# A change to a kernel

A Trainium2 kernel in raw Bass for eight cores. Each change is traced through the code before it is run; then its result is given, and at the end why.

## The inputs

From the reference program:

~~~python
D_MODEL = 1024
BATCH = 2
SEQ = 8192
DEPTH = 2
N_MIXERS = 2
CONV_WIDTH = 31
POOL_WINDOWS = (2, 4, 8, 16)
N_POOL_GROUPS = len(POOL_WINDOWS)
POOL_GROUP_DIM = D_MODEL // N_POOL_GROUPS
D_FF = ((8 * D_MODEL // 3 + 255) // 256) * 256
N_ADA = 6
EPS = 1e-6
N_CONV_LAYERS = (DEPTH + 1) // 2
N_POOL_LAYERS = DEPTH // 2
def setup_inputs(seed: int = 0) -> dict:
    key = jax.random.key(seed)
    ks = iter(jax.random.split(key, 32))
    D, F = D_MODEL, D_FF
    nrm = lambda shape, s: jax.random.normal(next(ks), shape, jnp.float32) * s
    return {
        "x": nrm((BATCH, SEQ, D), 1.0),
        "c": nrm((BATCH, D), 1.0),
        "ada_w": nrm((DEPTH, D, N_ADA * D), 0.5 * D ** -0.5),
        "ada_b": nrm((DEPTH, N_ADA * D), 0.01),
        "norm_mix_g": 1.0 + nrm((DEPTH, D), 0.02),
        "norm_ffn_g": 1.0 + nrm((DEPTH, D), 0.02),
        "conv_w1": nrm((N_CONV_LAYERS, D, 2 * D), D ** -0.5),
        "conv_b1": nrm((N_CONV_LAYERS, 2 * D), 0.01),
        "conv_wdw": nrm((N_CONV_LAYERS, CONV_WIDTH, D), CONV_WIDTH ** -0.5),
        "conv_bdw": nrm((N_CONV_LAYERS, D), 0.01),
        "conv_ln_g": 1.0 + nrm((N_CONV_LAYERS, D), 0.02),
        "conv_ln_b": nrm((N_CONV_LAYERS, D), 0.01),
        "conv_w2": nrm((N_CONV_LAYERS, D, D), D ** -0.5),
        "conv_b2": nrm((N_CONV_LAYERS, D), 0.01),
        "pool_w": nrm((N_POOL_LAYERS, N_POOL_GROUPS, POOL_GROUP_DIM, POOL_GROUP_DIM), POOL_GROUP_DIM ** -0.5),
        "pool_ls": 1.0 + nrm((N_POOL_LAYERS, D), 0.02),
        "ffn_w_gate": nrm((DEPTH, D, F), D ** -0.5),
        "ffn_w_up": nrm((DEPTH, D, F), D ** -0.5),
        "ffn_w_down": nrm((DEPTH, F, D), F ** -0.5),
        "final_g": 1.0 + nrm((D,), 0.02),
    }
~~~

## The kernel

This version passes the check below. Parts that the changes do not touch are left out, as marked.

~~~python
import numpy as np
import contextlib
import concourse.bass as bass
import concourse.mybir as mybir
from concourse.bass_utils import run_bass_kernel_spmd
F32 = mybir.dt.float32
BF16 = mybir.dt.bfloat16
U8 = mybir.dt.uint8
AF = mybir.ActivationFunctionType
ALU = mybir.AluOpType
DSIZE = {F32: 4, BF16: 2, U8: 1}
D = 1024
NCH = 8
# ... lines 14 to 23 left out
NTL = len(TB0)
TILES = list(range(NTL))
SKIP = {"a1": 0, "a3": 4, "f0": 4, "pm": 4, "f1": 6, "fin": 6}
# ... lines 27 to 29 left out
PIECES = [(0, 4), (4, 4), (8, 4), (12, 4), (16, 3), (19, 3)]
NP = len(PIECES)
# ... lines 32 to 46 left out
class Ev:
    def __init__(self, sem, keys, step=1):
        self.sem = sem
        self.at = {k: step * (i + 1) for i, k in enumerate(keys)}
# ... lines 51 to 55 left out
def spread(groups, steps):
    out, s = [], 0
    for g in range(groups):
        k = -(-(steps - s) // (groups - g))
        out.append(list(range(s, s + k)))
        s += k
    return out
PE_LEN = {"mods": 5, "bw": 5, "st": 8, "pw1": 16, "conv": 3, "pw2": 8, "g": 8, "u": 8, "dn": 4, "q": 3, "mix": 5}
CHAIN_LEN = {"st": 0, "rt": 32, "rc": 8, "sc": 5, "ln": 7, "q": 9, "mix": 8, "sq": 3, "xb": 3, "y": 4, "mods": 6}
def weave(base, *tracks):
    out = []
    for n, (t, lo, hi) in enumerate([(base, 0, 1)] + list(tracks)):
        w = [(PE_LEN if n == 0 else CHAIN_LEN).get(s[0], 0) for s in t]
        total, at = max(1, sum(w)), 0
        for s, v in zip(t, w):
            out.append((lo + (hi - lo) * (at + (v / 2 if n == 0 else 0)) / total, n, s))
            at += v
    return [s for _, _, s in sorted(out, key=lambda v: v[:2])]
def sq(k, j):
    return [("sq", k, j, c) for c in range(NCH)]
def norm(k, j):
    return [("st", k, j), ("rt", k, j), ("rc", k, j)] + [("sc", k, j, c) for c in range(NCH)]
def lnorm(j):
    return [("st", "a3", j), ("rt", "a3", j), ("rc", "a3", j)] + [("ln", j, c) for c in range(NCH)]
def with_squares(steps, k, j):
    out = []
    for c, s in enumerate(steps):
        out += [s] + ([("sq", k, j, c - 1)] if c else [])
    return out + [("sq", k, j, NCH - 1)]
def ffn_unit(unit, before, k=None):
    dn = [("dn",) + before + (do,) for do in range(NCH)] if before else []
    dn = with_squares(dn, k, before[2]) if k else dn
    if not unit:
        return dn
    out = []
    for fi, share in enumerate(spread(PIECES[unit[1]][1], len(dn))):
        out += [("g",) + unit + (fi,), ("u",) + unit + (fi,)] + [dn[i] for i in share]
    return out
def first_order():
    out = sq("a1", 0) + [("st", "a1", 0), ("rt", "a1", 0), ("rc", "a1", 0), ("mods", 2), ("mods", 3), ("der", 0, "mix")]
    out += [("sc", "a1", 0, c) for c in range(NCH)]
    for j in TILES:
        steps = [("pw1", oc, j) for oc in range(4)]
        for oc in range(4 if j == 0 else 0):
            steps.insert(2 * oc + 1, ("mask", oc))
        if j == 0:
            nxt = sq("a1", 1) + norm("a1", 1)
            steps = [("mods", 0), ("mods", 1), ("der", 0, "sh"), ("bw", 0)] + steps[:4] + [("bw", 1)] + steps[4:]
            out += steps[:8] + nxt[:9] + steps[8:11] + nxt[9:11] + steps[11:] + nxt[11:]
        elif j + 1 < NTL:
            nxt = sq("a1", j + 1) + norm("a1", j + 1)
            out += nxt[:8] + steps[:1] + nxt[8:11] + steps[1:2] + nxt[11:14] + steps[2:3] + nxt[14:17] + steps[3:] + nxt[17:]
        else:
            out += steps
    base = [(oc, j) for oc in range(4, NCH) for j in TILES]
    after = {i: [] for i in range(len(base))}
    for c, at in enumerate(((1, 2), (3, 4), (5, 6), (8, 9), (10, 11), (13, 14), (18, 19))):
        for g in range(NG):
            after[at[g // 4]].append(("conv", c, g))
    for c, at in ((2, 3), (3, 5), (4, 7), (5, 10), (6, 12), (7, 15)):
        for q in range(4):
            after[at + q // 2].append(("cm", c, q))
    for i in range(4, 9):
        after[1 + 4 * (i - 4)] += [("mods", i), ("ada", i + 1)]
    after[5].append(("der", 0, "gm"))
    for i, t in enumerate([("xb", j, c) for j in TILES for c in range(NCH)]):
        after[8 + i // 4].append(t)
    out += [("cm", c, q) for c in range(2) for q in range(4)]
    for i, (oc, j) in enumerate(base):
        out += [("bw", oc // 2)] if j == 0 and oc % 2 == 0 else []
        out += [("pw1", oc, j)] + ([("mask", oc)] if j == 0 else []) + after[i]
# ... lines 127 to 134 stand in the diff
            out += norm("f0", k - 2)[:2]
            tracks.append((norm("f0", k - 2)[2:], 0, 0.45))
        if k < NTL:
            tracks.append((lnorm(k), 0.3 if k > 1 else 0, 0.95))
        if k + 1 < NTL:
            tracks.append((sq("a3", k + 1), 0.6, 1))
# ... lines 141 to 187 stand in the diff
            last = before[:2] == (1, NP - 1)
            fin = []
            if p == NP - 1 and j >= 2:
                out += norm("fin", j - 2)[:2]
                fin = [("rc", "fin", j - 2)] + [("y", j - 2, c) for c in range(NCH)]
            out += weave(ffn_unit((1, p, j), before, "fin" if last else None), (fin, 0, 1))
            if j == 0 and p + 2 < NP and p > 0:
                out.append(("wt", 1, p + 2))
            before = (1, p, j)
    j = NTL - 2
    out += norm("fin", j)[:2] + weave(ffn_unit(None, before, "fin"),
                                      ([("rc", "fin", j)] + [("y", j, c) for c in range(NCH)], 0, 1))
    j = NTL - 1
    return out + norm("fin", j)[:3] + [("y", j, c) for c in range(NCH)]
def build_nc():
    nc = bass.Bass("TRN2", target_bir_lowering=False)
    x_d = nc.dram_tensor("x", [128, NCH, NT], F32, kind="ExternalInput").ap()
    pv_d = nc.dram_tensor("pv", [128, NPV], F32, kind="ExternalInput").ap()
    adaw_d = nc.dram_tensor("adaw", [2, N_ADA_BLK, 128, NCH * ADA_BLK], F32, kind="ExternalInput").ap()
    w1_d = nc.dram_tensor("w1", [4, 128, NCH * 512], F32, kind="ExternalInput").ap()
    wv_d = nc.dram_tensor("wv", [128, NCH * TAP * PH], F32, kind="ExternalInput").ap()
    w2_d = nc.dram_tensor("w2", [128, NCH * D], F32, kind="ExternalInput").ap()
    wg_d = nc.dram_tensor("wg", [2, 128, NCH * FF], F32, kind="ExternalInput").ap()
    wu_d = nc.dram_tensor("wu", [2, 128, NCH * FF], F32, kind="ExternalInput").ap()
    wd_d = nc.dram_tensor("wd", [2, 128, NFC * D], F32, kind="ExternalInput").ap()
    pw_d = nc.dram_tensor("pw", [128, 4 * 2 * 256], F32, kind="ExternalInput").ap()
    band_d = nc.dram_tensor("band", [128, 4 * BANDC], F32, kind="ExternalInput").ap()
    y_d = nc.dram_tensor("y", [128, NCH, TOK], F32, kind="ExternalOutput").ap()
    with contextlib.ExitStack() as st:
        SB_BYTES = 212480
        sb = st.enter_context(nc.sbuf_tensor("sb", [128, SB_BYTES], U8))
        ps = st.enter_context(nc.psum_tensor("ps", [128, 4096], F32))
        cur = [0]
        def carve(nbytes):
            a = cur[0]
            cur[0] = a + (nbytes + 63) // 64 * 64
            assert cur[0] <= SB_BYTES, ("SBUF overflow", cur[0])
            return a
        def view(off, shape, dt):
            n = int(np.prod(shape)) * DSIZE[dt]
            a = sb[:, off:off + n].bitcast(dt)
            if len(shape) == 2:
                a = a.rearrange("p (a b) -> p a b", a=shape[0])
            elif len(shape) == 3:
                a = a.rearrange("p (a b c) -> p a b c", a=shape[0], b=shape[1])
            return a
        def cols(buf, n):
            return buf[:, :n].rearrange("p (s b) -> p s b", s=PH)
        X = view(carve(NCH * NT * 4), [NCH, NT], F32)
        UV_off = carve(NCH * NT * 2)
        UV = view(UV_off, [NCH, PH, NB], BF16)
        PVS = view(carve(NPV * 4), [NPV], F32)
        MOD = view(carve(2 * 48 * 4), [2, 48], F32)
        DER = view(carve(2 * 6 * 8 * 4), [2, 6, 8], F32)
        CACT = view(carve(8 * 2), [8], BF16)
        CSIL = view(carve(8 * 4), [8], F32)
        SHB = view(carve(8 * 2), [8], BF16)
        B1E = view(carve(16 * 4), [16], F32)
        EQ = view(carve(16 * 2), [16], BF16)
        ONESD = view(carve(128 * 2), [128], BF16)
        EPSB = view(carve(4), [1], F32)
        RS = [view(carve(NMAX * 4), [NMAX], F32) for _ in range(2)]
        TB = [view(carve(NMAX * 4), [NMAX], F32) for _ in range(2)]
        SG = [view(carve(NMAX * 4), [NMAX], F32) for _ in range(2)]
        SLOT = 3 * NCH * NF * 128 * 2
        SQ_BYTES = NCH * 416 * 2
        HA_off = carve(NCH * NT * 2)
        HA = view(HA_off, [NCH, NT], BF16)
        SQF = view(HA_off + SLOT, [NCH, 416], BF16)
        MEAN = view(HA_off + SLOT + SQ_BYTES, [416], F32)
        R_off = carve(2 * SLOT + 320)
        W1_off = [R_off, R_off + NCH * 512 * 2, UV_off + 6 * NT * 2, R_off + NCH * 512 * 2]
        W1 = [view(o, [NCH, 512], BF16) for o in W1_off]
        W2 = view(R_off, [NCH, D], BF16)
        SQA = view(R_off + NCH * D * 2, [NCH, 416], BF16)
        CM_off = R_off + NCH * D * 2
        CM = [view(CM_off + i * TAP * 256, [TAP, 16, PH], BF16) for i in range(2)]
        UP_off = CM_off + 2 * TAP * 256
        UP = [view(UP_off + i * NG * NB * 2, [NG, NB], BF16) for i in range(3)]
        SQ1 = view(UP_off + NG * NB * 2, [NCH, NMAX], BF16)
        assert UP_off + 3 * NG * NB * 2 <= R_off + 2 * SLOT + 320
        slot_off = [HA_off, R_off + SLOT, R_off]
        ring = []
        for b in slot_off:
# ... lines 272 to 278 stand in the diff
        SQP = view(P_off + 4096 + 3520 + 5 * D * 2, [NCH, 416], BF16)
        assert 4 * BANDC * 2 <= 3520 and 4096 + 3520 + 5 * D * 2 + SQ_BYTES <= SLOT
        ADA_off = carve(NCH * ADA_BLK * 2)
        ADA = view(ADA_off, [NCH, ADA_BLK], BF16)
        ADA4 = [view(o, [NCH, ADA_BLK], BF16) for o in (UV_off + 4 * NT * 2, ADA_off, HA_off, HA_off + NCH * ADA_BLK * 2)]
        HM = view(ADA_off, [NCH, 416], BF16)
        Z_off = carve(2 * NF * 416 * 2)
        Z = [view(Z_off + i * NF * 416 * 2, [NF, 416], BF16) for i in range(2)]
        WV = view(Z_off, [NCH * TAP, PH], BF16)
        PSB = [ps[:, b * 512:(b + 1) * 512] for b in range(8)]
        def pv(name, i=0, n=1):
            return PVS[:, PV[name] + i: PV[name] + i + n]
        def mod_vec(L, v):
            return MOD[:, L, v * 8:(v + 1) * 8]
        def xv(k, j, c):
            t = X[:, c, PH * TB0[j]:PH * (TB0[j] + TNB[j])].rearrange("p (s b) -> p s b", s=PH)
            return t[:, :, TNB[j] - blocks(k, j)[1]:]
        def uv(k, j, c):
            b0, nb = blocks(k, j)
            return UV[:, c, :, b0:b0 + nb]
        ALL = order()
        def of(*kinds):
            return [s for s in ALL if s[0] in kinds]
        PAIR = of("pw1", "g")
        PAIR_I = {s: i for i, s in enumerate(PAIR)}
        OUT = of("conv", "pw2", "dn", "mix")
        OUT_I = {s: i for i, s in enumerate(OUT)}
        ONE = [s for s in ALL if s[0] in ("mods", "bw") or s[:2] == ("st", "a3") or s[0] == "q" and s[3] == 0]
        ONE_I = {s: i for i, s in enumerate(ONE)}
        ZERO = [s for s in ALL if s[0] == "st" or s[0] == "q" and s[3] == 1]
        ZERO_I = {s: i for i, s in enumerate(ZERO)}
        TBS = [s for s in of("sc", "ln") if s[1] != "a1"]
        TBS_I = {s: i for i, s in enumerate(TBS)}
        STS = of("st")
        UNITS = []
        for s in of("g"):
            if s[1:4] not in UNITS:
# ... lines 316 to 321 stand in the diff
        d_x = [sem("d_x%d" % j) for j in TILES]
        d_ada4 = [sem("d_ada4_%d" % i) for i in range(4)]
        d_ada = sem("d_ada")
        d_wv = sem("d_wv")
        d_w1 = [sem("d_w1_%d" % i) for i in range(4)]
        d_w2 = [sem("d_w2_%d" % i) for i in range(2)]
        d_pw = sem("d_pw")
        d_up = [sem("d_up%d" % i) for i in range(3)]
        d_v = [sem("d_v%d" % i) for i in range(3)]
        d_rg = [[sem("d_r%s%d" % (k, i)) for i in range(3)] for k in "gud"]
        d_y = sem("d_y")
        pe_mod = Ev(sem("pe_mod"), of("mods"))
        pe_bw = Ev(sem("pe_bw"), of("bw"))
        pe_stat = Ev(sem("pe_stat"), STS)
        pe_pw1 = Ev(sem("pe_pw1"), of("pw1"))
        pe_g = Ev(sem("pe_g"), of("g"))
        pe_u = Ev(sem("pe_u"), of("u"))
        pe_out = Ev(sem("pe_out"), OUT)
        pe_q = Ev(sem("pe_q"), of("q"))
        act_csil = Ev(sem("act_csil"), [0])
        act_sq = Ev(sem("act_sq"), of("sq"))
        act_mean = Ev(sem("act_mean"), TILES)
        act_rt = Ev(sem("act_rt"), of("rt"))
        act_tb = Ev(sem("act_tb"), TBS)
        act_sg = Ev(sem("act_sg"), PAIR)
        act_v = Ev(sem("act_v"), of("conv"))
        act_xb = Ev(sem("act_xb"), of("xb"))
        act_q = Ev(sem("act_q"), of("q"))
        dve_const = Ev(sem("dve_const"), range(4))
        dve_mod = Ev(sem("dve_mod"), of("mods"))
        dve_b1 = Ev(sem("dve_b1"), of("bw"))
        dve_h = Ev(sem("dve_h"), [s for s in of("sc") if s[1] == "a1"])
        dve_der = Ev(sem("dve_der"), [(L, w) for _, L, k in of("der") for w in ((k, "gm2") if k == "gm" else (k,))])
        dve_var = Ev(sem("dve_var"), [(j, i) for j in TILES for i in range(2)])
        dve_rs = Ev(sem("dve_rs"), of("rc"))
        dve_cen = Ev(sem("dve_cen"), of("ln"))
        dve_tb = Ev(sem("dve_tb"), TBS)
        dve_u = Ev(sem("dve_u"), of("pw1"))
        dve_mask = Ev(sem("dve_mask"), of("mask"))
        dve_cm = Ev(sem("dve_cm"), of("cm"))
        dve_x = Ev(sem("dve_x"), of("pw2", "dn", "mix"))
# ... lines 363 to 371 stand in the diff
            return RS[1] if k in ("a3", "pm") else RS[0]
        def last_use(k, j):
            return {"a3": ("ln", j, NCH - 1), "fin": ("y", j, NCH - 1)}.get(k, ("sc", k, j, NCH - 1))
        def b1_col(oc, gate):
            return B1E[:, 4 * (oc // 2) + 2 * gate + oc % 2:][:, :1]
        def pair_banks(s):
            i = PAIR_I[("g",) + s[1:] if s[0] == "u" else s] % 2
            return PSB[2 + 2 * i], PSB[3 + 2 * i]
        def out_bank(s):
            return PSB[6 + OUT_I[s] % 2]
        def part(j, i):
            if i < 0:
                return 0, PH * 2, Q[0]
            return (PH * 2 if j == 0 else 0) + i * PH * QB[j], PH * QB[j], Q[(1 + 4 * j + i) % 5]
        def band_own(j, i, g, lo=0):
            rows = PH * QB[j]
            o = 0 if j else PH * 13 + PH * 12 * (0 if i else 1 + lo)
            return BAND[:rows, g, o:o + rows]
        def band_past(j, i, g):
            o = PH * (13 + 3 * 12) + 16 * (2 if (j, i) == (0, 0) else 1 if j == 0 or (j, i) == (1, 0) else 0)
            return BAND[:part(*past(j, i))[1], g, o:o + 16]
        def past(j, i):
            return (j, i - 1) if i or j == 0 else (j - 1, 3)
        with nc.Block() as block:
            @block.sync
            def _(e):
                def up_load(c):
                    e.wait_ge(dve_u.sem, dve_u.at["pw1", c, NTL - 1])
                    e.wait_ge(dve_mask.sem, dve_mask.at["mask", c])
                    if c == 0:
                        e.wait_ge(pe_stat.sem, pe_stat.at["st", "a1", NTL - 1])
                    if c >= 3:
                        e.wait_ge(d_v[c % 3], 16 * NG * (c // 3))
                    for g in range(NG):
                        e.dma_start(out=UP[c % 3][:, g, :],
                                    in_=UV[16 * g:16 * (g + 1), c].rearrange("p s b -> p (s b)")).then_inc(d_up[c % 3], 16)
                def v_store(c):
                    for g in range(NG):
                        e.wait_ge(act_v.sem, act_v.at["conv", c, g])
                        if g == 0:
                            e.wait_ge(d_up[c % 3], 16 * NG * (c // 3 + 1))
                        e.dma_start(out=UV[16 * g:16 * (g + 1), c, :, 4:NB], in_=UP[c % 3][:, g, 4:NB]).then_inc(d_v[c % 3], 16)
                e.dma_start(out=PVS, in_=pv_d).then_inc(d_pv, 16)
                for j in TILES:
# ... lines 416 to 419 left out
                    a, b = PH * TB0[j], PH * (TB0[j] + TNB[j])
                    e.dma_start(out=X[:, :, a:b], in_=x_d[:, :, a:b]).then_inc(d_x[j], 16)
                up_load(0)
                for c in range(1, NCH):
                    up_load(c)
                    v_store(c - 1)
                v_store(NCH - 1)
                for j in TILES:
                    b0, nb = blocks("fin", j)
                    a = PH * (b0 - HB)
                    if j in (0, NTL - 1):
                        for c in range(NCH):
                            e.wait_ge(dve_y.sem, dve_y.at["y", j, c])
                            e.dma_start(out=y_d[:, c, a:a + PH * nb].rearrange("p (s b) -> p s b", s=PH),
                                        in_=xv("fin", j, c)).then_inc(d_y, 16)
                    else:
                        e.wait_ge(dve_y.sem, dve_y.at["y", j, NCH - 1])
                        e.dma_start(out=y_d[:, :, a:a + PH * nb], in_=X[:, :, PH * b0:PH * (b0 + nb)]).then_inc(d_y, 16)
                e.wait_ge(d_y, 16 * (NTL - 2 + 2 * NCH))
            @block.gpsimd
            def _(e):
                def ada(i):
                    L, b = divmod(i, N_ADA_BLK)
                    src = adaw_d[L, b].rearrange("p (k c) -> p k c", k=NCH)
                    if i < 4:
                        e.dma_start(out=ADA4[i], in_=src).then_inc(d_ada4[i], 16)
                        return
                    if i == 4:
                        e.wait_ge(pe_mod.sem, pe_mod.at["mods", 1])
                    else:
                        e.wait_ge(pe_mod.sem, pe_mod.at["mods", i - 1])
                    e.dma_start(out=ADA, in_=src).then_inc(d_ada, 16)
                def w1(b):
                    if b == 3:
                        e.wait_ge(pe_pw1.sem, pe_pw1.at["pw1", 3, NTL - 1])
                    e.dma_start(out=W1[b], in_=w1_d[b].rearrange("p (k c) -> p k c", k=NCH)).then_inc(d_w1[b], 16)
                def w2(h):
                    e.wait_ge(pe_pw1.sem, pe_pw1.at["pw1", 7 if h else 1, NTL - 1])
                    if h == 1:
                        e.wait_ge(d_v[(NCH - 1) % 3], 16 * NG * ((NCH - 1) // 3 + 1))
                    a = NCH // 2
                    e.dma_start(out=W2[:, a * h:a * (h + 1), :],
                                in_=w2_d[:, a * h * D:a * (h + 1) * D].rearrange("p (k c) -> p k c", k=a)).then_inc(d_w2[h], 16)
# ... lines 463 to 469 stand in the diff
                    elif r == 1:
                        for c in range(NCH - 3, NCH):
                            e.wait_ge(d_v[c % 3], 16 * NG * (c // 3 + 1))
                        e.wait_ge(pe_out.sem, pe_out.at["conv", NCH - 1, NG - 1])
# ... lines 474 to 484 stand in the diff
                    e.dma_start(out=u[:, :, :nf * 128],
                                in_=wu_d[L, :, off:off + NCH * nf * 128].rearrange("p (k c) -> p k c", k=NCH)).then_inc(d_rg[1][s], 16)
                    e.dma_start(out=d[:, :nf, :],
                                in_=wd_d[L, :, f0 * D:(f0 + nf) * D].rearrange("p (f c) -> p f c", f=nf)).then_inc(d_rg[2][s], 16)
                ada(2)
                ada(3)
                e.wait_ge(d_x[0], 16)
                w1(0)
                ada(0)
                ada(1)
                e.wait_ge(d_x[1], 16)
                w1(1)
                e.wait_ge(d_x[NTL - 1], 16)
                e.dma_start(out=WV, in_=wv_d.rearrange("p (a r) -> p a r", r=PH)).then_inc(d_wv, 16)
                w1(2)
                ada(4)
                w1(3)
                w2(0)
                for s in ALL:
                    if s[0] == "ada":
                        ada(s[1])
                    elif s[0] == "w2":
                        w2(s[1])
# ... lines 508 to 514 stand in the diff
            def _(e):
                def out_free(s):
                    i = OUT_I[s]
                    if i >= 2:
                        t = OUT[i - 2]
                        if t[0] == "conv":
                            e.wait_ge(act_v.sem, act_v.at[t])
                        else:
                            e.wait_ge(dve_x.sem, dve_x.at[t])
                def pair_free(s):
                    i = PAIR_I[s]
                    if i >= 2:
                        t = PAIR[i - 2]
                        if t[0] == "pw1":
                            e.wait_ge(dve_u.sem, dve_u.at[t])
                        else:
                            e.wait_ge(dve_z.sem, dve_z.at[("u",) + t[1:]])
                def one_free(s):
                    i = ONE_I[s]
                    if i:
                        t = ONE[i - 1]
                        if t[0] == "mods":
                            e.wait_ge(dve_mod.sem, dve_mod.at[t])
                        elif t[0] == "bw":
                            e.wait_ge(dve_b1.sem, dve_b1.at[t])
                        elif t[0] == "q":
                            e.wait_ge(act_q.sem, act_q.at[t])
                        else:
                            e.wait_ge(dve_var.sem, dve_var.at[t[2], 1])
                def zero_free(s):
                    i = ZERO_I[s]
                    if i:
                        t = ZERO[i - 1]
                        if t[0] == "q":
                            e.wait_ge(act_q.sem, act_q.at[t])
                        elif t[1] == "a3":
                            e.wait_ge(act_mean.sem, act_mean.at[t[2]])
                        else:
                            e.wait_ge(act_rt.sem, act_rt.at[("rt",) + t[1:]])
                def mods(s):
                    i = s[1]
                    if i < 4:
                        e.wait_ge(d_ada4[i], 16)
# ... lines 558 to 577 left out
                def stat(s):
# ... lines 579 to 583 left out
                    if k == "a3":
                        one_free(s)
                        for c in range(NCH):
                            e.wait_ge(act_sq.sem, act_sq.at["sq", k, j, c])
                            e.matmul(cols(PSB[0], n), ONESD, uv(k, j, c), start=c == 0, stop=c == NCH - 1)
                    bank = PSB[1] if k == "a3" else PSB[0]
                    for c in range(NCH):
                        e.wait_ge(act_sq.sem, act_sq.at["sq", k, j, c])
# ... lines 592 to 612 left out
                def conv(s):
# ... lines 614 to 622 left out
                    m.then_inc(pe_out.sem, 1)
                def pw2(s):
# ... lines 625 to 635 left out
                    m.then_inc(pe_out.sem, 1)
                def gate(s):
# ... lines 638 to 641 left out
                    if j == 0 and fi == 0:
                        e.wait_ge(d_rg[0][slot_of(L, p)], ring_need(L, p))
                    for kc in range(NCH):
                        if p == 0 and fi == 0:
                            e.wait_ge(act_tb.sem, act_tb.at["sc", k, j, kc])
                        m = e.matmul(cols(pair_banks(s)[0], n), ring[slot_of(L, p)][0][:, kc, fi * 128:(fi + 1) * 128],
                                     uv(k, j, kc), start=kc == 0, stop=kc == NCH - 1)
                    m.then_inc(pe_g.sem, 1)
                def up(s):
# ... lines 651 to 653 left out
                    if j == 0 and fi == 0:
                        e.wait_ge(d_rg[1][slot_of(L, p)], ring_need(L, p))
                    for kc in range(NCH):
                        m = e.matmul(cols(pair_banks(s)[1], n), ring[slot_of(L, p)][1][:, kc, fi * 128:(fi + 1) * 128],
                                     uv(k, j, kc), start=kc == 0, stop=kc == NCH - 1)
                    m.then_inc(pe_u.sem, 1)
                def down(s):
# ... lines 661 to 663 left out
                    if j == 0 and do == 0:
                        e.wait_ge(d_rg[2][slot_of(L, p)], ring_need(L, p))
                    out_free(s)
                    z = Z[UNIT_I[L, p, j] % 2]
                    for fi in range(nf):
                        if do == 0:
                            e.wait_ge(dve_z.sem, dve_z.at["u", L, p, j, fi])
                        m = e.matmul(out_bank(s)[:, :n], ring[slot_of(L, p)][2][:, fi, do * 128:(do + 1) * 128], z[:, fi, :n],
                                     start=fi == 0, stop=fi == nf - 1)
                    m.then_inc(pe_out.sem, 1)
                def q(s):
# ... lines 675 to 682 left out
                    for g in (2 * h, 2 * h + 1):
                        for kc in range(2):
                            if i <= 0:
                                e.wait_ge(act_tb.sem, act_tb.at["sc", "pm", j, 2 * g + kc])
# ... lines 687 to 689 left out
                def mix(s):
                    _, j, co = s
                    n = ncols("f1", j)
                    g = co // 2
                    out_free(s)
                    bank = cols(out_bank(s), n)
                    for i in range(4):
                        if co % 4 == 0:
                            e.wait_ge(act_q.sem, act_q.at["q", j, i, co // 4])
# ... lines 699 to 701 left out
                        for lo in range(2 if twice else 1):
                            e.matmul(bank[:, :, b0:b0 + QB[j]], own[:rows, co * 128:(co + 1) * 128],
                                     band_own(j, i, g, lo).rearrange("p (s b) -> p s b", s=PH), start=lo == 0, stop=False)
                        _, rows, old = part(*past(j, i))
                        m = e.matmul(bank[:, :, b0:b0 + 2], old[:rows, co * 128:(co + 1) * 128],
                                     band_past(j, i, g).rearrange("p (s b) -> p s b", s=PH), start=False, stop=True)
                    m.then_inc(pe_out.sem, 1)
                for s in ALL:
                    if s[0] == "mods":
                        mods(s)
                    elif s[0] == "bw":
                        shift_bias(s)
                    elif s[0] == "st":
                        stat(s)
                    elif s[0] == "pw1":
                        pw1(s)
                    elif s[0] == "conv":
                        conv(s)
                    elif s[0] == "pw2":
                        pw2(s)
                    elif s[0] == "g":
                        gate(s)
                    elif s[0] == "u":
                        up(s)
                    elif s[0] == "dn":
                        down(s)
                    elif s[0] == "q":
                        q(s)
                    elif s[0] == "mix":
                        mix(s)
            @block.scalar
            def _(e):
                def square(s):
                    _, k, j, c = s
                    n = ncols(k, j)
                    if c == 0:
                        same = [t for t in STS if sq_buf(t[1]) is sq_buf(k)]
                        i = same.index(("st", k, j))
                        if i:
                            e.wait_ge(pe_stat.sem, pe_stat.at[same[i - 1]])
                        if k == "a1":
                            e.wait_ge(d_x[j], 16)
                        if k == "a3" and j == 0:
                            e.wait_ge(pe_out.sem, pe_out.at["conv", NCH - 1, NG - 1])
# ... lines 746 to 752 stand in the diff
                        e.wait_ge(dve_x.sem, dve_x.at["pw2", j, c])
                    if k == "pm":
                        e.wait_ge(dve_x.sem, dve_x.at["dn", 0, NP - 1, j, c])
                    if k == "f1":
                        e.wait_ge(dve_x.sem, dve_x.at["mix", j, c])
                    if k == "fin":
                        e.wait_ge(dve_x.sem, dve_x.at["dn", 1, NP - 1, j, c])
                    src = uv(k, j, c) if k == "a3" else xv(k, j, c)
                    e.activation(cols(sq_buf(k)[:, c], n), src, AF.Square).then_inc(act_sq.sem, 1)
                def root(s):
                    _, k, j = s
                    n = ncols(k, j)
                    rs = rs_buf(k)
                    same = [t for t in of("rt") if rs_buf(t[1]) is rs]
                    i = same.index(s)
                    e.wait_ge(pe_stat.sem, pe_stat.at["st", k, j])
                    if i:
                        t = last_use(*same[i - 1][1:])
                        if t[0] == "y":
                            e.wait_ge(dve_y.sem, dve_y.at[t])
                        elif t[1] == "a1":
                            e.wait_ge(dve_h.sem, dve_h.at[t])
                        else:
                            e.wait_ge(dve_tb.sem, dve_tb.at[t])
                    if k == "a3":
                        e.copy(MEAN[:, :n], PSB[0][:, :n]).then_inc(act_mean.sem, 1)
                        e.wait_ge(dve_var.sem, dve_var.at[j, 1])
                        e.activation(rs[:, :n], rs[:, :n], AF.Sqrt, bias=EPSB[:, 0:1]).then_inc(act_rt.sem, 1)
                    else:
                        e.activation(rs[:, :n], PSB[0][:, :n], AF.Sqrt, bias=EPSB[:, 0:1]).then_inc(act_rt.sem, 1)
                def normed(s):
                    _, k, j, c = s
                    n = ncols(k, j)
                    L = 1 if k in ("pm", "f1") else 0
                    mix = k == "pm"
                    gm = DER[:, L, 0 if mix else 3, :]
                    sh = mod_vec(L, 0 if mix else 3)
                    e.wait_ge(dve_tb.sem, dve_tb.at[s])
                    src = cols(TB[TBS_I[s] % 2], n)
                    dst = uv(k, j, c)
                    if k == "pm":
                        if c == 0 and j:
                            e.wait_ge(pe_q.sem, pe_q.at["q", j - 1, 3, 1])
                        a = 0
                        if j == 0:
                            a = PH * 2
                            e.activation(cols(HM[:, c], a), src[:, :, 0:2], AF.Identity, bias=sh[:, c:c + 1],
                                         scale=gm[:, c:c + 1])
# ... lines 801 to 803 left out
                    e.activation(dst, src, AF.Identity, bias=sh[:, c:c + 1], scale=gm[:, c:c + 1]).then_inc(act_tb.sem, 1)
                def ln(s):
                    _, j, c = s
                    n = ncols("a3", j)
                    e.wait_ge(dve_tb.sem, dve_tb.at[s])
                    e.activation(uv("a3", j, c), cols(TB[TBS_I[s] % 2], n), AF.Silu, bias=pv("lnb", c),
# ... lines 810 to 832 left out
                def conv(s):
                    _, c, g = s
                    n = NB - 4
                    e.wait_ge(pe_out.sem, pe_out.at[s])
# ... lines 837 to 844 left out
                def q(s):
# ... lines 846 to 848 left out
                    if j:
                        e.wait_ge(pe_out.sem, pe_out.at["mix", j - 1, NCH - 1])
# ... lines 851 to 854 left out
                for s in ALL:
                    if s[0] == "sq":
# ... lines 857 to 859 left out
                    elif s[0] == "sc" and s in TBS_I:
                        if s == ("sc", "f0", 0, 0):
                            e.wait_ge(dve_der.sem, dve_der.at[0, "ffn"])
                        if s == ("sc", "pm", 0, 0):
                            e.wait_ge(dve_der.sem, dve_der.at[1, "gf"])
# ... lines 865 to 878 left out
            def _(e):
# ... lines 880 to 884 left out
                def derive(s):
                    _, L, which = s
                    b = {"sh": 1, "mix": 3, "gm": 5, "ffn": 9, "gf": 11}[which]
                    e.wait_ge(dve_mod.sem, dve_mod.at["mods", L * N_ADA_BLK + b])
                    if which == "sh":
                        e.tensor_copy(SHB, mod_vec(0, 0)).then_inc(dve_der.sem, 1)
                    elif which == "mix":
                        e.scalar_tensor_tensor(DER[:, L, 0, :], mod_vec(L, 1), 1.0, pv("nmg", L * 8, 8), ALU.add,
                                               ALU.mult).then_inc(dve_der.sem, 1)
                    elif which == "gm":
                        e.tensor_scalar(DER[:, L, 1, :], mod_vec(L, 2), 1.0, None, ALU.add).then_inc(dve_der.sem, 1)
                        e.wait_ge(dve_der.sem, dve_der.at[L, "gm"])
                        e.tensor_tensor(DER[:, L, 2, :], DER[:, L, 1, :], pv("b2" if L == 0 else "pls", 0, 8),
                                        ALU.mult).then_inc(dve_der.sem, 1)
                    elif which == "ffn":
# ... lines 900 to 907 left out
                def recip(s):
# ... lines 909 to 911 left out
                    if k == "a3":
# ... lines 913 to 935 left out
                def modulated(s):
# ... lines 937 to 939 left out
                    if c == 0:
                        e.wait_ge(dve_rs.sem, dve_rs.at["rc", k, j])
                        if j == 0:
                            e.wait_ge(dve_der.sem, dve_der.at[0, "mix"])
                    e.scalar_tensor_tensor(cols(HA[:, c, a:a + n], n), xv(k, j, c), DER[:, 0, 0, c:c + 1], cols(rs_buf(k), n),
                                           ALU.mult, ALU.mult).then_inc(dve_h.sem, 1)
                def ln(s):
                    _, j, c = s
                    n = ncols("a3", j)
                    if c == 0:
                        e.wait_ge(dve_rs.sem, dve_rs.at["rc", "a3", j])
                    tb = tb_free(s)
                    e.tensor_tensor(cols(tb, n), uv("a3", j, c), cols(MEAN, n), ALU.subtract).then_inc(dve_cen.sem, 1)
                    e.wait_ge(dve_cen.sem, dve_cen.at[s])
                    e.tensor_tensor(tb[:, :n], tb[:, :n], rs_buf("a3")[:, :n], ALU.mult).then_inc(dve_tb.sem, 1)
# ... lines 955 to 964 left out
                def conv_matrices(s):
# ... lines 966 to 969 left out
                    if c >= 2:
                        e.wait_ge(pe_out.sem, pe_out.at["conv", c - 2, NG - 1])
# ... lines 972 to 987 left out
                def update(s, k, j, c, gate):
                    n = ncols(k, j)
                    e.wait_ge(pe_out.sem, pe_out.at[s])
                    e.scalar_tensor_tensor(xv(k, j, c), cols(out_bank(s), n), gate, xv(k, j, c), ALU.mult,
                                           ALU.add).then_inc(dve_x.sem, 1)
                def final(s):
# ... lines 994 to 997 left out
                    e.wait_ge(act_sq.sem, act_sq.at["sq", "fin", j, c])
# ... lines 999 to 1006 left out
                for s in ALL:
                    if s[0] == "mods":
# ... lines 1009 to 1011 left out
                    elif s[0] == "der":
# ... lines 1013 to 1027 left out
                    elif s[0] == "pw2":
                        if s[2] == 0:
                            e.wait_ge(dve_der.sem, dve_der.at[0, "gm"])
# ... lines 1031 to 1034 left out
                    elif s[0] == "dn":
                        _, L, p, j, do = s
                        if j == 0 and do == 0 and p == 0:
                            e.wait_ge(dve_der.sem, dve_der.at[L, "gf"])
                        update(s, "f%d" % L, j, do, DER[:, L, 4, do:do + 1])
                    elif s[0] == "mix":
                        if s[2] == 0:
                            e.wait_ge(dve_der.sem, dve_der.at[1, "gm2"])
                        update(s, "f1", s[1], s[2], DER[:, 1, 2, s[2]:s[2] + 1])
# ... lines 1044 to 1067 left out
def prepare_inputs(x, c, ada_w, ada_b, norm_mix_g, norm_ffn_g, conv_w1, conv_b1, conv_wdw, conv_bdw,
# ... lines 1069 to 1072 left out
    B, S, _ = x.shape
# ... lines 1074 to 1079 left out
    for b in range(4):
        pick = np.concatenate([np.arange((2 * b) * 128, (2 * b + 2) * 128),
                               D + np.arange((2 * b) * 128, (2 * b + 2) * 128)])
        parts.append(_kmajor(w1[:, pick]).reshape(128, -1))
# ... lines 1084 to 1096 left out
    def piece_major(w):
        parts = []
        for (f0, nf) in PIECES:
            parts.append(_kmajor(w[:, f0 * 128:(f0 + nf) * 128]).reshape(128, -1))
# ... lines 1101 to 1107 left out
    for start in (False, True):
        bl = np.zeros((128, 4, BANDC), f)
        for g, w in enumerate(POOL_W):
# ... lines 1111 to 1117 left out
        bands.append(bl.reshape(128, -1))
    in_maps = []
    for core in range(n_cores):
# ... lines 1121 to 1129 left out
        xl = np.concatenate([xp[TB0[j]:TB0[j] + TNB[j]].transpose(3, 2, 1, 0).reshape(128, NCH, -1) for j in TILES], axis=2)
# ... lines 1131 to 1149 left out
        in_maps.append({"x": xl, "pv": pvv, "adaw": adaw, "w1": w1l, "wv": wv, "w2": w2l, "wg": wgl, "wu": wul,
                        "wd": wdl, "pw": pwl, "band": bands[1 if k == 0 else 0]})
    return in_maps
def untile(y):
    out = np.empty((TOK // PH, PH, D), np.float32)
    for j in TILES:
# ... lines 1156 to 1159 left out
def assemble(results, B, S):
    per_seq = S // TOK
    out = np.empty((B, S, D), np.float32)
    for core, r in enumerate(results):
# ... lines 1164 to 1168 left out
def kernel(**inputs):
    x = inputs["x"]
    B, S, _ = x.shape
# ... lines 1172 to 1176 left out
~~~

## The check

Each version is built for the chip and then run in the instruction-level simulator with its race detector on. The run must end, and the outputs must be finite and agree with the reference within bounds. A version can fail by a data race, a semaphore race, a deadlock, NaN or inf, wrong values, a read of memory that it has not written, or a refusal by the build. The simulator fills memory that was never written with NaN and refuses most reads of bytes that still belong to an earlier tile. The race detector takes semaphore waits and drains, with what follows from them, as order. Queue order serves between TensorE's matmuls and transposes, except in the row-tile case below; on another engine it does not order a compute instruction's write after an earlier compute instruction's read, whatever the distance. It also counts as data races, when nothing orders them, two engines on one PSUM bank and 32-partition quadrant, reads included; two matmuls from different row tiles of one tiling mode into one bank and quadrant; and two Pool instructions in which different Q7 cores both read or both write the same 16 partitions, the cores being counted from each operand's start partition. A wait on an engine's compute instruction covers its earlier compute instructions. Most reads of SBUF or PSUM bytes last written under another tensor's name are refused, padding included.

## Change 1, to the kernel above

~~~diff
--- before.py
+++ after.py
@@ -127,8 +127,8 @@
     return out + [("conv", NCH - 1, g) for g in range(NG)]
 def order():
     out = first_order()
-    out += sq("a3", 0) + [("mods", 9), ("der", 0, "ffn"), ("ada", 10), ("w2", 1), ("wt", 0, 0)]
-    units = [(0, 0, j) for j in TILES]
+    out += sq("a3", 0) + [("mods", 9), ("der", 0, "ffn"), ("ada", 10), ("w2", 1), ("wt", 0, 0), ("wt", 0, 1)]
+    before = None
     for k in range(NTL + 3):
         tracks = []
         if 2 <= k < NTL + 2:
@@ -141,47 +141,58 @@
         if k in (2, 4):
             n = 9 + k // 2
             out += [("mods", n), ("ada", n + 1)] + ([("der", 0, "gf")] if k == 4 else [])
-        if k == 4:
-            tracks.append(([("wt", 0, 1)], 0, 1))
         if k == NTL + 1:
             tracks.append(([("wt", 0, 2)], 0, 1))
         pw2 = with_squares([("pw2", k - 1, do) for do in range(NCH)], "f0", k - 1) if 1 <= k <= NTL else []
-        u = ffn_unit(units[k - 3], units[k - 4] if k >= 4 else None) if k >= 3 else []
+        u = []
+        for p in range(2 if k >= 3 else 0):
+            u += ffn_unit((0, p, k - 3), before)
+            before = (0, p, k - 3)
         base = weave(u, (pw2, 0.1, 1)) if u else pw2
         out += weave(base, *tracks) if base else [s for t in tracks for s in t[0]]
-    before = units[-1]
+    units = [(0, p, j) for p in range(2, NP - 2) for j in TILES]
+    units += [(0, NP - 2, j) for j in range(3)]
     n = 12
-    for p in range(1, NP - 1):
+    for unit in units:
+        _, p, j = unit
+        m = []
+        if n < 24:
+            m = [("mods", n)] + ([("ada", n + 1)] if n < 23 else [])
+            if n == 23:
+                m += [("der", 1, w) for w in ("mix", "gm", "ffn", "gf")]
+            n += 1
+        out += weave(ffn_unit(unit, before), (m, 0.5, 0.5))
+        if p == 2 and j in (0, 1):
+            out.append(("wt", 0, 3 + j))
+        elif p == 3 and j == 0:
+            out.append(("wt", 0, NP - 1))
+        elif p == NP - 2 and j == 0:
+            out.append(("pool",))
+        before = unit
+    units = [(0, NP - 1, 0), (0, NP - 2, 3), (0, NP - 1, 1), (0, NP - 2, 4)] + [(0, NP - 1, j) for j in (2, 3, 4)]
+    units += [(1, 0, j) for j in TILES]
+    at = {u[2]: i for i, u in enumerate(units) if u[:2] == (0, NP - 1)}
+    for u, unit in enumerate(units):
+        steps = ffn_unit(unit, before, "pm" if before[:2] == (0, NP - 1) else None)
+        tracks = []
         for j in TILES:
-            m = []
-            if n < 24 and (p, j) != (1, 0):
-                m = [("mods", n)] + ([("ada", n + 1)] if n < 23 else [])
-                if n == 23:
-                    m += [("der", 1, w) for w in ("mix", "gm", "ffn", "gf")]
-                n += 1
-            out += weave(ffn_unit((0, p, j), before), (m, 0.5, 0.5))
-            if j == 0:
-                out.append(("wt", 0, p + 2) if p + 2 < NP else ("wt", 1, p + 2 - NP))
-            before = (0, p, j)
-    units = [(0, NP - 1, j) for j in TILES] + [(1, 0, j) for j in TILES]
-    for u, unit in enumerate(units):
-        k = "pm" if before[:2] == (0, NP - 1) else None
-        steps = ffn_unit(unit, before, k)
-        tracks = []
-        if 0 <= u - 2 < NTL:
-            out += norm("pm", u - 2)[:2]
-            tracks.append((norm("pm", u - 2)[2:], 0.55, 1))
-        if 0 <= u - 3 < NTL:
-            qs = [("q", u - 3, i, h) for i in range(-1 if u == 3 else 0, 4) for h in range(2)]
-            mix = with_squares([("mix", u - 3, co) for co in range(NCH)], "f1", u - 3)
-            tracks += [(qs, 0, 0.5), (mix, 0.5, 1)]
-        if 0 <= u - 4 < NTL:
-            tracks.append((norm("f1", u - 4), 0, 0.5))
+            if u == at[j] + 2:
+                out += norm("pm", j)[:2]
+                tracks.append((norm("pm", j)[2:], 0.55, 1))
+        for j in TILES:
+            if u == at[j] + 3:
+                qs = [("q", j, i, h) for i in range(0 if j else -1, 4) for h in range(2)]
+                mix = with_squares([("mix", j, co) for co in range(NCH)], "f1", j)
+                tracks += [(qs, 0, 0.5), (mix, 0.5, 1)]
+            if u == at[j] + 4:
+                tracks.append((norm("f1", j), 0, 0.5))
         out += weave(steps, *tracks)
-        if u == 0:
-            out.append(("pool",))
-        if u == NTL + 2:
-            out += [("wt", 1, 1), ("wt", 1, 2)]
+        if u == 4:
+            out.append(("wt", 1, 0))
+        if u == 7:
+            out.append(("wt", 1, 1))
+        if u == at[NTL - 1] + 3:
+            out.append(("wt", 1, 2))
         before = unit
     for p in range(1, NP):
         for j in TILES:
@@ -272,7 +283,7 @@
             ring.append((view(b, [NCH, NF * 128], BF16),
                          view(b + NCH * NF * 128 * 2, [NCH, NF * 128], BF16),
                          view(b + 2 * NCH * NF * 128 * 2, [NF, D], BF16)))
-        P_off = slot_off[1]
+        P_off = slot_off[0]
         PW = view(P_off, [4, 2, 256], BF16)
         BAND = view(P_off + 4096, [4, BANDC], BF16)
         Q = [view(P_off + 4096 + 3520 + i * D * 2, [D], BF16) for i in range(5)]
@@ -316,6 +327,7 @@
                 UNITS.append(s[1:4])
         UNIT_I = {u: i for i, u in enumerate(UNITS)}
         RING = [(L, p) for L in (0, 1) for p in range(NP)]
+        RING_SLOT = [0, 1, 2, 0, 1, 2, 1, 2, 0, 1, 2, 0]
         def sem(name):
             return st.enter_context(nc.semaphore(name))
         d_pv = sem("d_pv")
@@ -363,9 +375,9 @@
         dve_z = Ev(sem("dve_z"), of("u"))
         dve_y = Ev(sem("dve_y"), of("y"))
         def slot_of(L, p):
-            return RING.index((L, p)) % 3
+            return RING_SLOT[RING.index((L, p))]
         def ring_need(L, p):
-            return 16 * (RING.index((L, p)) // 3 + 1)
+            return 16 * RING_SLOT[:RING.index((L, p)) + 1].count(slot_of(L, p))
         def sq_buf(k):
             return {"a1": SQ1, "a3": SQA, "pm": SQP}.get(k, SQF)
         def rs_buf(k):
@@ -463,7 +475,7 @@
                 def weights(L, p):
                     f0, nf = PIECES[p]
                     r = RING.index((L, p))
-                    s = r % 3
+                    s = RING_SLOT[r]
                     g, u, d = ring[s]
                     if r == 0:
                         e.wait_ge(pe_pw1.sem, pe_pw1.at["pw1", NCH - 1, NTL - 1])
@@ -474,11 +486,12 @@
                     elif r == 2:
                         e.wait_ge(pe_out.sem, pe_out.at["pw2", NTL - 1, NCH - 1])
                         e.wait_ge(pe_stat.sem, pe_stat.at["st", "a3", NTL - 1])
-                    elif r == 7:
+                    elif r == 8:
                         e.wait_ge(pe_out.sem, pe_out.at["mix", NTL - 1, NCH - 1])
                         e.wait_ge(pe_stat.sem, pe_stat.at["st", "pm", NTL - 1])
                     else:
-                        e.wait_ge(pe_out.sem, pe_out.at[("dn",) + RING[r - 3] + (NTL - 1, NCH - 1)])
+                        prev = max(i for i in range(r) if RING_SLOT[i] == s)
+                        e.wait_ge(pe_out.sem, pe_out.at[("dn",) + RING[prev] + (NTL - 1, NCH - 1)])
                     off = NCH * 128 * f0
                     e.dma_start(out=g[:, :, :nf * 128],
                                 in_=wg_d[L, :, off:off + NCH * nf * 128].rearrange("p (k c) -> p k c", k=NCH)).then_inc(d_rg[0][s], 16)
@@ -508,7 +521,7 @@
                     elif s[0] == "wt":
                         weights(s[1], s[2])
                     elif s[0] == "pool":
-                        e.wait_ge(pe_out.sem, pe_out.at["dn", 0, NP - 2, NTL - 1, NCH - 1])
+                        e.wait_ge(pe_out.sem, pe_out.at["dn", 0, NP - 3, NTL - 1, NCH - 1])
                         e.dma_start(out=PW, in_=pw_d.rearrange("p (g k c) -> p g k c", g=4, k=2)).then_inc(d_pw, 16)
                         e.dma_start(out=BAND, in_=band_d.rearrange("p (g c) -> p g c", g=4)).then_inc(d_pw, 16)
             @block.tensor
@@ -746,7 +759,7 @@
                         if k == "f0" and j == 0:
                             e.wait_ge(pe_pw1.sem, pe_pw1.at["pw1", NCH - 1, NTL - 1])
                         if k == "pm" and j == 0:
-                            e.wait_ge(pe_out.sem, pe_out.at["dn", 0, NP - 2, NTL - 1, NCH - 1])
+                            e.wait_ge(pe_out.sem, pe_out.at["dn", 0, NP - 3, NTL - 1, NCH - 1])
                     if k == "a3":
                         e.wait_ge(d_v[c % 3], 16 * NG * (c // 3 + 1))
                     if k == "f0":
~~~

### Trace

1. The hunks in order.
 - `order()`, prologue: ("wt",0,1) moves up beside ("wt",0,0); the `units` list becomes `before = None`.
 - `order()`, k loop: ("wt",0,1) at k == 4 goes. For k >= 3 each step now emits two units, (0,0,k-3) and (0,1,k-3), carrying `before` across.
 - `order()`, middle: units p = 2, 3 over all tiles, then (0,4,0..2), carry mods 12..23. The last list interleaves pieces 5 and 4; ("pool",) and the later "wt" steps move.
 - `P_off`: `slot_off[1]` becomes `slot_off[0]`, so PW, BAND, Q and SQP move to the HA region.
 - `RING_SLOT`, `slot_of`, `ring_need`: an explicit slot table, with counts on d_rg.
 - `weights`: slot from the table, the special case r == 7 becomes r == 8, and the previous owner is found by search.
 - Pool load and "pm" square: waits on dn of piece NP-3 instead of NP-2.

2. Slot table. RING holds (0,0)..(0,5) at r = 0..5 and (1,0)..(1,5) at r = 6..11. The slots are 0,1,2,0,1,2,1,2,0,1,2,0. Slot 0 takes r = 0, 3, 8, 11; slot 1 takes 1, 4, 6, 9; slot 2 takes 2, 5, 7, 10. `ring_need` for r = 3 counts two zeros, giving 32; for r = 6 it is 48; for r = 8 it is 48; for r = 11 it is 64. Each is 16 times the number of loads put on that slot's semaphore, the current one included, so the counts agree.

3. Does moving the pool buffers into slot 0 meet a live owner? The owner before the pool is r = 3, which is (0,3) = (0,NP-3). The Pool queue waits for `pe_out.at["dn", 0, NP - 3, NTL - 1, NCH - 1]`, and the pm square of tile 0 waits for the same value. The next owner, r = 8, waits for the last mix and the last pm statistics. Space: SLOT is 3*8*4*128*2 = 24576 bytes, and the use is 4096 + 3520 + 10240 + 6656 = 24512, inside the existing assert. SQF and MEAN start at HA_off + SLOT, past it. This closes on those waits and that sum.

4. Early ("wt",0,1). r = 1 writes slot 1 at R_off + 24576. W2 and SQA end at R_off + 16384 + 6656 = R_off + 23040, below it. CM and UP do reach into slot 1; the r == 1 branch waits for the v stores (d_v) and for the last conv. Issuing it earlier on the gpsimd queue asks for nothing later than those, so it neither overwrites nor blocks.

5. Later loads. ("wt",0,3) comes after unit (0,2,0) and waits for dn (0,0,4,7). That step is emitted at k = 7 inside unit (0,1,4), earlier in ALL. ("wt",0,4) waits for dn (0,1,4,7), emitted inside unit (0,2,0), also earlier. ("wt",0,5) on slot 2 waits for dn (0,2,4,7), emitted inside (0,3,0), after which it stands. No inversion here.

6. mods in the middle. n runs 12..23 over the first twelve of 13 units, p = 2 and 3 giving ten and (0,4,0), (0,4,1) the rest. The derivations for layer 1 follow mods 23 and come before any pm step. The order holds.

7. Now the k loop, by hand. For k = 0, 1, 2, u is empty. At k = 2 the context line `n = 9 + k // 2` puts mods 10 and ada 11 into the order. At k = 3 the inner loop runs p = 0: `ffn_unit((0,0,0), None)` gives only g and u steps, and `before` becomes (0,0,0). Then p = 1: `ffn_unit((0,1,0), (0,0,0))` builds `dn = [("dn",) + before + (do,) ...]`, so dn (0,0,0,0)..(0,0,0,7) enter ALL at k = 3.

8. What must precede the first dn? The DVE branch reads: `if j == 0 and do == 0 and p == 0:` then `e.wait_ge(dve_der.sem, dve_der.at[L, "gf"])`. This fires for dn (0,0,0,0). Where is ("der",0,"gf") placed? The unchanged line is `out += [("mods", n), ("ada", n + 1)] + ([("der", 0, "gf")] if k == 4 else [])`. It sits at k = 4, a whole step after that dn.

9. Values. dve_der keys follow ALL: (0,mix) = 1, (0,sh) = 2, (0,gm) = 3, (0,gm2) = 4, (0,ffn) = 5, (0,gf) = 6. Before k = 4 only five increments exist. The DVE stream goes through `for s in ALL`, so it reaches the wait for 6 before its own derive step that would raise the semaphore to 6. `derive` increments dve_der from DVE instructions, and no other printed engine code does so.

10. Could another engine release it? The body of the "ffn"/"gf" branch is left out, but it stands in the DVE's `derive`, and its key is listed once for (0,"gf"). Besides, the derive waits for mods 11, which the tensor engine also issues only at k = 4. In the old order the first dn came at k = 4, since `units[k - 4]` needed k >= 4, and the derive preceded the weave there. The Trainium skill gives each engine its own instruction stream, and its VectorE queue as strict FIFO, so a later derive cannot overtake the waiting step.

11. Spread of the stop. dn (0,0,0,0) never increments dve_x, so the tensor engine halts in `out_free` when an output two places later wants that bank: PSB[6] and PSB[7] alternate by `OUT_I[s] % 2`. The pw2 steps woven into the same k also lie in OUT and then wait for their own updates. The final stores wait for dve_y steps that never come. Nothing times out of this.

12. Weighing. The slot table, pool move and load order close on their waits. The self-wait of the DVE on dve_der value 6 is met on every schedule, at the first down projection, and before any later region is touched. The forecast is a deadlock.

Verdict before the run: it deadlocks (chance of passing: 3 in 100).

### Result

The version deadlocked.

~~~text
DeadlockException: Deadlock detected!
simulate(): machine quiescent with 5 timeline(s) still parked — deadlock:
  Core 0: DVE waits for an instruction of its own.
  Core 0: DVE is stuck at I-13020 (EventSemaphore, just before kernel.py:1004): dve_der (Sem156) is 5 and must be >= 6. DVE I-13093 (TensorScalarPtr, kernel.py:916) would add 1, but comes 73 instructions after this wait, on the same engine; 5 more instructions would add to it.
  Core 0: ACT is stuck at I-11124 (EventSemaphore, just before kernel.py:822): dve_tb (Sem160) is 40 and must be >= 41. DVE I-13029 (TensorTensor, kernel.py:967) would add 1, but comes 9 instructions after I-13020, where DVE is stuck; 119 more instructions would add to it.
  Core 0: PE is stuck at I-2653 (EventSemaphore, just before kernel.py:647): dve_x (Sem164) is 21 and must be >= 22. DVE I-13022 (TensorScalarPtr, kernel.py:1004) would add 1, but comes 2 instructions after I-13020, where DVE is stuck; 538 more instructions would add to it.
  Core 0: SP is stuck at I-277 (EventSemaphore, just before kernel.py:445): dve_y (Sem166) is 0 and must be >= 1. DVE I-15059 (TensorScalarPtr, kernel.py:1012) would add 1, but comes 2039 instructions after I-13020, where DVE is stuck; 39 more instructions would add to it.
  Core 0: PL is stuck at I-363 (EventSemaphore, just before kernel.py:463): pe_mod (Sem135) is 11 and must be >= 12. PE I-2811 (Matmult, kernel.py:578) would add 1, but comes 158 instructions after I-2653, where PE is stuck; 12 more instructions would add to it.
~~~

## Trying a fix

Steps 7 to 10 found this fault: dn (0, 0, 0, 0) enters at k = 3, while mods 11 and ("der", 0, "gf") still stand at k == 4. In the message, DVE waits at I-13020 for dve_der 6, has 5, and its own I-13093 would raise it 73 instructions later.

~~~diff
--- before.py
+++ after.py
@@ -139,7 +139,7 @@
         if k + 1 < NTL:
             tracks.append((sq("a3", k + 1), 0.6, 1))
-        if k in (2, 4):
-            n = 9 + k // 2
-            out += [("mods", n), ("ada", n + 1)] + ([("der", 0, "gf")] if k == 4 else [])
+        if k in (2, 3):
+            n = 8 + k
+            out += [("mods", n), ("ada", n + 1)] + ([("der", 0, "gf")] if k == 3 else [])
         if k == NTL + 1:
             tracks.append(([("wt", 0, 2)], 0, 1))
~~~

Mods 10 stays at k = 2; mods 11, ada 12 and the gf derivation now precede the weave at k = 3, hence the first dn. Ada 11 is queued at k = 2 behind weights (0, 1), whose waits end with the convolutions, so mods 11 gets its data. Counts and key order stay the same. The later slot loads and pm tiles close on printed waits; a fault in left-out Z or ADA waits is the remaining risk. Chance of passing: 88 in 100.

The patched version passed the check.

The run confirms that the program ends with right values and no reported race; it was not run on a chip. The patch cures the fault by producing "gf" before its first reader, and keeps the paired units, slot table and pool move. It gives up only the later place of mods 11, ada 12 and the gf derivation. The clean run also meets the risk named over the left-out Z and ADA waits.

## Why change 1 failed

The rule: the DVE, like the other compute engines, takes its steps from `for s in ALL` in order, so a step that raises a semaphore has to stand in ALL before the first step on its own engine that waits for that count. It comes from the code, and the Trainium skill's strict FIFO for VectorE agrees: a chip would hang as well (not run). Before the change, the list position alone protected this wait.

The trace in hindsight. The forecast was right, and by the real cause. Steps 7 to 9 decided it, and the message bears them out.

Step 11 has one false phrase: the pw2 steps "wait for their own updates". In `out_free` an output waits for the update of `OUT[i - 2]`, not its own. The halt of the tensor engine and the missing final stores that the step describes are otherwise borne out.

Steps 4 and 10 touch left-out lines: TAP is not printed, nor the ffn/gf branch. The message confirms that the missing increment comes later on the DVE. The patched version passes with the slot table, pool move and load order of steps 2 to 6 in place; no run tested those hunks alone.

To carry over. When a schedule change pulls work to an earlier step of a shared order list, check each wait at that work's first trip against where its producer stands in the list, above all when both run on the same in-order engine.
